# A change to a kernel

A Trainium2 kernel in Tile. Each change is traced through the code before it is run; then its result is given, and at the end why.

## The inputs

From the reference program:

~~~python
D_MODEL = 2048
BATCH = 1
SEQ = 256
DEPTH = 2
N_MIXERS = 2
HEAD_DIM = 128
EPS = 1e-6
FOX_HEADS = D_MODEL // HEAD_DIM
FOX_BLOCK = 128
DIL_PATTERNS = ((128, 1), (512, 4), (2048, 16))
N_GROUPS = len(DIL_PATTERNS)
DIL_SPAN = 128
DIL_HEADS = D_MODEL // (2 * HEAD_DIM)
DIL_V_DIM = D_MODEL // DIL_HEADS
ALIBI_MAX_EXP = 8.0
D_FF = 4 * D_MODEL
N_FOX_LAYERS = (DEPTH + 1) // 2
N_DIL_LAYERS = DEPTH // 2
kernel_name = "fox_dilated_hybrid_trunk"
_drawn_inputs = setup_inputs
def setup_inputs(seed: int = 0) -> dict:
    key = jax.random.key(seed)
    ks = jax.random.split(key, 16)
    D = D_MODEL
    nrm = lambda k, shape, fan_in: jax.random.normal(k, shape, jnp.float32) * fan_in ** -0.5
    x = jax.random.normal(ks[0], (BATCH, SEQ, D), jnp.float32)
    fox_qkv = nrm(ks[1], (N_FOX_LAYERS, D, 3 * FOX_HEADS * HEAD_DIM), D)
    fox_fg = 0.1 * nrm(ks[2], (N_FOX_LAYERS, D, FOX_HEADS), D)
    fox_w_in = jnp.concatenate([fox_qkv, fox_fg], axis=-1)
    fox_b_f = 3.0 + 0.1 * jax.random.normal(ks[3], (N_FOX_LAYERS, FOX_HEADS), jnp.float32)
    fox_q_gain = 1.0 + 0.02 * jax.random.normal(ks[4], (N_FOX_LAYERS, HEAD_DIM), jnp.float32)
    fox_k_gain = 1.0 + 0.02 * jax.random.normal(ks[5], (N_FOX_LAYERS, HEAD_DIM), jnp.float32)
    fox_w_out = nrm(ks[6], (N_FOX_LAYERS, FOX_HEADS * HEAD_DIM, D), FOX_HEADS * HEAD_DIM)
    dil_cols = 2 * N_GROUPS * DIL_HEADS * HEAD_DIM + DIL_HEADS * DIL_V_DIM
    dil_w_in = nrm(ks[7], (N_DIL_LAYERS, D, dil_cols), D)
    dil_q_gain = 1.0 + 0.02 * jax.random.normal(ks[8], (N_DIL_LAYERS, N_GROUPS, HEAD_DIM), jnp.float32)
    dil_k_gain = 1.0 + 0.02 * jax.random.normal(ks[9], (N_DIL_LAYERS, N_GROUPS, HEAD_DIM), jnp.float32)
    dil_w_out = nrm(ks[10], (N_DIL_LAYERS, DIL_HEADS * DIL_V_DIM, D), DIL_HEADS * DIL_V_DIM)
    mix_norm_g = 1.0 + 0.02 * jax.random.normal(ks[11], (DEPTH, D), jnp.float32)
    mlp_norm_g = 1.0 + 0.02 * jax.random.normal(ks[12], (DEPTH, D), jnp.float32)
    mlp_w_up = nrm(ks[13], (DEPTH, D, D_FF), D)
    mlp_w_down = nrm(ks[14], (DEPTH, D_FF, D), D_FF)
    return {"x": x, "fox_w_in": fox_w_in, "fox_b_f": fox_b_f, "fox_q_gain": fox_q_gain,
            "fox_k_gain": fox_k_gain, "fox_w_out": fox_w_out, "dil_w_in": dil_w_in,
            "dil_q_gain": dil_q_gain, "dil_k_gain": dil_k_gain, "dil_w_out": dil_w_out,
            "mix_norm_g": mix_norm_g, "mlp_norm_g": mlp_norm_g,
            "mlp_w_up": mlp_w_up, "mlp_w_down": mlp_w_down}
def setup_inputs(seed=0):
    import zlib
    import numpy as np
    out = dict(_drawn_inputs(seed))
    spreads = {}
    factors = {'fox_b_f': 23.272,
     'fox_q_gain': 8.0,
     'fox_k_gain': 8.0,
     'dil_q_gain': 8.0,
     'dil_k_gain': 8.0,
     'mix_norm_g': 4.687}
    for name, (base, spread) in spreads.items():
        noise = np.random.default_rng([zlib.crc32(name.encode()), seed]).standard_normal(out[name].shape)
        drawn = base * np.exp(spread * noise) if base else spread * noise
        out[name] = __import__('jax').numpy.asarray(drawn.astype(out[name].dtype))
    for name, factor in factors.items():
        out[name] = (out[name] * factor).astype(out[name].dtype)
    return out
~~~

## The kernel

This version passes the check below. Parts that the changes do not touch are left out, as marked.

~~~python
import math
from contextlib import ExitStack
import concourse.bass as bass
import concourse.tile as tile
from concourse import mybir
from concourse.masks import make_identity
from concourse._compat import with_exitstack
F32 = mybir.dt.float32
F32R = mybir.dt.float32r
I32 = mybir.dt.int32
AF = mybir.ActivationFunctionType
ALU = mybir.AluOpType
AX = mybir.AxisListType
PSUM = bass.MemoryType.PSUM
P = 128
D = 2048
S = 256
NT = S // P
NC = 512
NX = D // NC
KC = D // P
DFF = 4 * D
FH = 16
DH = 8
EPS = 1e-6
BIG = 1e30
SCALE = 128.0 ** -0.5
DILATION = (1, 4, 16)
SPAN = 128
N_SLOPES = 3 * DH
RAW_BUFS = 5
W_BUFS = 5
W_SUB = 2
RAW_SUB = 2
# ... lines 35 to 48 stand in the diff
        self.live = []
        self.done = set()
        self.running = False
        self.each_step = None
    def spawn(self, gen):
        self.live.append([self.now, None, gen])
        if not self.running:
            self._run()
    def _run(self):
        self.running = True
        for job in list(self.live):
            while job[0] <= self.now and (job[1] is None or job[1] in self.done):
                try:
                    got = next(job[2])
                except StopIteration:
                    self.live.remove(job)
                    break
                if isinstance(got, int):
                    job[0], job[1] = self.now + got, None
# ... lines 68 to 72 left out
    def tick(self):
        self.now += 1
        self._run()
        self.each_step()
    def need(self, key):
        tries = 0
        while key not in self.done:
            self.tick()
            tries += 1
            assert tries < 10000, key
@with_exitstack
def trunk(ctx: ExitStack, tc, x, fox_w_in, fox_b_f, fox_q_gain, fox_k_gain, fox_w_out, dil_w_in,
          dil_q_gain, dil_k_gain, dil_w_out, mix_norm_g, mlp_norm_g, mlp_w_up, mlp_w_down, out):
# ... lines 86 to 93 stand in the diff
        while at and traced[at - 1] is not pinned["last"]:
            at -= 1
        for i in traced[at:]:
            before = pinned.get(i.engine)
            if before is not None:
                tc.add_manual_dep(
                    i, before.name,
                    mybir.DependencyInfo(mybir.DependencyClass.NoSync, mybir.DependencyReason.DATA),
                    reason="in the order of the trace")
            pinned[i.engine] = i
        pinned["last"] = traced[-1]
    const = ctx.enter_context(tc.tile_pool(name="const", bufs=1))
    act = ctx.enter_context(tc.tile_pool(name="act", bufs=1))
    wpool = ctx.enter_context(tc.tile_pool(name="wpool", bufs=1))
# ... lines 108 to 114 stand in the diff
    pinned["last"] = nc.gpsimd.memset(warm, 0.0).ins
    jobs.each_step = pin
    ident = const.tile([P, P], F32, name="ident")
# ... lines 118 to 124 stand in the diff
        for _ in range(times):
            nc.tensor.matmul(spare, zeros[:, 0:P], zeros, start=True, stop=True)
    wake(7)
    gain = const.tile([P, 4 * KC + 8], F32, name="gain")
    MLP_G, FOX_G, DIL_G = 2 * KC + 8, 2 * KC, 2 * KC + 2
    def gain_rows(name, sources):
        rows = work.tile([2 * KC + 8, P], F32, tag="s", name=name, bufs=S_BUFS)
        at = 0
        for src in sources:
            nc.sync.dma_start(rows[at:at + src.shape[0], :], src)
            at += src.shape[0]
        return rows[0:at, :]
    def gain_columns(name, rows, at):
        n = rows.shape[0]
        ps = ps_tp.tile([P, 512], F32, tag="tp", name=f"ps_{name}")
        nc.tensor.transpose(ps[:, :n], rows, ident[:n, :n])
        nc.vector.tensor_copy(gain[:, at:at + n], ps[:, :n])
# ... lines 142 to 145 left out
    wfs = work.tile([P, KC, 2 * FH], F32R, tag="t1", name="wfs")
    tables = {}
    def distances():
        di = work.tile([P, 3 * P], I32, tag="s", name="di", bufs=S_BUFS)
# ... lines 150 to 152 left out
    def more_constants():
        yield 5
        wf = work.tile([P, KC, FH], F32, tag="t2", name="wf")
        nc.sync.dma_start(wf, fox_w_in[0][:, 3 * D:3 * D + FH].rearrange("(c p) n -> p c n", p=P))
        nc.sync.dma_start(bf, fox_b_f.to_broadcast([P, FH]))
        rows = gain_rows("g_rest", [fox_q_gain, fox_k_gain, dil_q_gain[0], dil_k_gain[0],
# ... lines 159 to 161 left out
        nc.scalar.copy(wfs[:, :, 0:FH], wf)
        nc.vector.tensor_sub(wfs[:, :, FH:2 * FH], wf, wfs[:, :, 0:FH].bitcast(F32))
        jobs.done.add("wf")
        yield 1
        gain_columns("g_rest", rows, FOX_G)
# ... lines 167 to 169 left out
        mask = work.tile([P, 3 * P], F32, tag="t0", name="mask")
# ... lines 171 to 174 left out
        jobs.done.add("mask")
    def dilation_tables():
        yield ("n1", "halves")
        di = distances()
        yield 4
        df = work.tile([P, 3 * P], F32, tag="s", name="df", bufs=S_BUFS)
        nc.vector.tensor_copy(df, di)
        for g, r in enumerate(DILATION):
            t = work.tile([P, 3 * P], F32, tag=f"t{g}", name=f"dist{g}")
            ok = work.tile([P, 3 * P], F32, tag="s", name=f"ok{g}", bufs=S_BUFS)
# ... lines 185 to 188 left out
            if r > 1:
                ri = work.tile([P, 3 * P], I32, tag="s", name=f"ri{g}", bufs=S_BUFS)
                nc.vector.tensor_scalar(ri, di, r - 1, None, ALU.bitwise_and)
                nc.vector.tensor_copy(t, ri)
                nc.vector.tensor_scalar(t, t, 0.0, None, ALU.is_equal)
                nc.vector.tensor_mul(ok, ok, t)
                yield 4
            nc.vector.tensor_mul(t, df, ok)
            nc.vector.tensor_scalar(ok, ok, -BIG, BIG, ALU.mult, ALU.add)
            nc.vector.tensor_add(t, t, ok)
            tables[g] = t
            jobs.done.add(("table", g))
            yield 4
# ... lines 202 to 215 stand in the diff
                add(w, (a * P, b * P), cols)
    def add_out(w):
        add_group(*((w, [(n * NC, NC)]) for n in range(3)), parts=OUT_PARTS)
        for n in range(3, NX):
            add(w, (0, D), [(n * NC, NC)])
    for j in range(4):
# ... lines 222 to 243 stand in the diff
    add_mlp(0)
    for q4 in range(4):
        heads = [[(c, 2 * P), (3 * DH * P + c, 2 * P)] for c in (g * DH * P + q4 * 2 * P for g in range(3))]
        value = [(6 * DH * P + q4 * NC, NC)]
        if q4 == 0:
            add_group((dil_w_in[0], value), (dil_w_in[0], heads[0]))
        for cols in heads[1:] if q4 == 0 else heads + [value]:
            add(dil_w_in[0], (0, D), cols)
    add_out(dil_w_out[0])
    add_mlp(1)
    issued = {}
    def move(dst, src):
        nc.sync.dma_start(dst, src)
# ... lines 257 to 277 stand in the diff
        i = state["split"]
        if i >= len(units):
            return
        hi = wpool.tile([P, W_SUB, NC], F32R, tag="wh", name=f"wh{i}", bufs=W_BUFS)
        lo = wpool.tile([P, W_SUB, NC], F32R, tag="wl", name=f"wl{i}", bufs=W_BUFS)
        splits.append((hi, lo))
        state["split"] += 1
        for part in parts:
            split_part(i, part)
# ... lines 287 to 330 stand in the diff
    def by_column(acc, apart=NC // 2):
        return acc.rearrange("p (b n h) -> p b h n", n=apart, h=2)
# ... lines 333 to 341 stand in the diff
            hi, lo = (in_turn(w[:, i, :]) for w in splits[used[0]])
            ah, al = lhs(k)
            for t in range(NT):
                tok = slice(t * P, (t + 1) * P)
                first, last = k == 0, k == KC - 1
# ... lines 347 to 365 stand in the diff
            for n, post in enumerate(posts):
                if a == 0:
                    banks.append(new(n))
                steps(banks[n], range(a, b))
                if b == KC:
                    jobs.spawn(post(banks[n]))
    def last_product(keys, lhs, ready):
        parts = [(0, slice(0, NC)), (1, slice(0, S)), (1, slice(S, NC))]
        acc = sums() + [ps_tp.tile([P, NC], F32, tag="tp", name="last")]
        begin = used[0]
        steps = [(k, x) for k in range(KC // 2) for x in range(len(parts))]
        steps += [(k, x) for x in range(len(parts)) for k in range(KC // 2, KC)]
        for k, x in steps:
            jobs.need(keys(k))
            t, cols = parts[x]
            hi, lo = (in_turn(w[:, k % W_SUB, :])[:, 0, cols.start // 2:cols.stop // 2, :]
                      for w in splits[begin + k // W_SUB])
            ah, al = lhs(k)
            tok = slice(t * P, (t + 1) * P)
            first, last = k == 0, k == KC - 1
            to = acc[x][:, 0:cols.stop - cols.start]
            nc.tensor.matmul(to, ah[:, tok], hi, start=first, stop=False)
            nc.tensor.matmul(to, ah[:, tok], lo, start=False, stop=False)
            nc.tensor.matmul(to, al[:, tok], hi, start=False, stop=last)
            if last:
                ready(to, t, cols)
            if k < KC // 2 and x == len(parts) - 1:
                if k % W_SUB == W_SUB - 1:
                    split()
                jobs.tick()
    hT = {}
    rstd = {}
    def norm_begin(tag):
        rstd[tag] = small.tile([P, NT], F32, tag="rstd", name=f"rstd_{tag}", bufs=2)
        hT[tag] = [None] * (KC // 2)
        return small.tile([P, NT, NX], F32, tag="ssp", name=f"ssp_{tag}", bufs=2)
    def transposed_by_dma(tag, col, n):
        tiles = []
        for t in range(NT):
            if tag != "n2" and n == 2:
                if t == 0:
                    both = work.tile([P, 3, 3 * P], F32, tag="sd", name=f"turned_{tag}_{n}", bufs=1)
                tile_ = both.rearrange("p a b -> p (a b)")[:, t * NC:(t + 1) * NC]
            else:
                tile_ = work.tile([P, NC], F32, tag="w", name=f"turned_{tag}_{n}_{t}", bufs=6)
            blocks = dram.tile([4, 32, 4, P], F32, tag="blocks", name=f"blocks_{tag}_{n}_{t}", bufs=4)
            nc.vector.transpose(tile_.rearrange("p (j b r) -> p b j r", j=4, b=4),
                                xt[n][:, t, :].rearrange("p (b j c) -> p b j c", j=4, c=32))
            for i in range(4):
                move(blocks[:, :, i, :].rearrange("j c x -> c j x"),
                     tile_[32 * i:32 * i + 32].rearrange("p (j x) -> p j x", j=4))
            tiles.append((tile_, blocks))
        yield 3
        for tile_, blocks in tiles:
            move(tile_, blocks.rearrange("j c i x -> (j c) (i x)"))
        yield 11 if n else 9
        for half in range(2):
            pr = n * 2 + half
            both = act.tile([P, 2, 2, S], F32R, tag="hT", name=f"hT_{tag}_{pr}", bufs=KC // 2)
            for i in range(2):
                gc = gain[:, col + pr * 2 + i:col + pr * 2 + i + 1]
                for t in range(NT):
                    src = tiles[t][0].rearrange("p (i b r) -> p b i r", i=4, b=4)[:, half * 2 + i]
                    hi, lo = (both[:, i, x, t * P:(t + 1) * P].rearrange("p (i r) -> p i r", i=4) for x in range(2))
                    nc.scalar.activation(hi, src, AF.Copy, scale=gc)
                    nc.vector.scalar_tensor_tensor(lo, src, gc, hi.bitcast(F32), ALU.mult, ALU.subtract)
            hT[tag][pr] = both
            jobs.done.add((tag, pr))
            yield 1
    def token_sums(tag):
        to = work.tile([P, 4, P], F32, tag="vw", name=f"room_{tag}", bufs=1)
        for pr in range(KC // 2):
            yield (tag, pr)
            yield clear(4)
            whole = hT[tag][pr]
            nc.vector.tensor_add(to.rearrange("p (i t) n -> p i (t n)", i=2), whole[:, :, 0, :].bitcast(F32),
                                 whole[:, :, 1, :].bitcast(F32))
            a12, a22, a11, a21 = (to[:, i, :] for i in range(4))
            nc.vector.tensor_add(a21, a21, a22)
            nc.vector.tensor_sub(a11, a11, a21)
            nc.vector.tensor_add(to[:, 0:2, :], to[:, 0:2, :], a11.unsqueeze(1).to_broadcast([P, 2, P]))
            yield 2
            hi, lo = (work.tile([P, 4, P], F32R, tag=SUM_TAGS[2 * pr + x], name=f"sums_{tag}_{pr}_{x}", bufs=1)
# ... lines 449 to 454 left out
    sumT = {}
    def norm_chain(tag, col, n, ssp, wait, later):
# ... lines 457 to 459 left out
        else:
            for half in range(2):
                pr = n * 2 + half
                both = act.tile([P, 2, 2, S], F32R, tag="hT", name=f"hT_{tag}_{pr}", bufs=KC // 2)
# ... lines 464 to 491 left out
    def lhs_h(tag):
        def get(k):
            both = hT[tag][k // 2]
            return both[:, k % 2, 0, :], both[:, k % 2, 1, :]
# ... lines 496 to 498 left out
    def qk_chain(acc, tag, key, parts):
# ... lines 500 to 513 left out
        for t in range(NT):
# ... lines 515 to 521 left out
            blocks = dram.tile([4, 32, 4, P], F32, tag="blocks", name=f"blocks_{key}_{t}", bufs=4)
# ... lines 523 to 532 left out
        for t in range(NT):
            subs = []
            for n, (c, nh, gcol, (whole, hi, lo)) in enumerate(parts):
                keys = hi.shape[2] == S
                src = qn[t].rearrange("p i (h r) -> p h i r", h=4)[:, c // P:c // P + nh]
                to = sq[0].rearrange("p (n i x) -> p n i x", n=2, i=2)[:, n] if t else whole
# ... lines 539 to 541 left out
                at = slice(t * P, (t + 1) * P) if keys else slice(0, P)
                a, b = (x[:, :, at].rearrange("p i (h n) -> p i h n", h=2) for x in (hi, lo))
                of = to.rearrange("p i (n h) -> p i h n" if keys else "p i (h n) -> p i h n", h=2)
# ... lines 545 to 550 left out
    def v_chain(acc, tag, key, dst):
        yield (tag, "rstd")
        whole, v_hi, v_lo = dst
        by_rstd = [rstd[tag][:, t:t + 1] for t in range(NT)]
        nc.scalar.activation(halves(v_hi), by_column(acc[0]), AF.Copy, scale=by_rstd[0])
        nc.scalar.activation(halves(whole), by_column(acc[1]), AF.Copy, scale=by_rstd[1])
# ... lines 557 to 563 left out
    def pv(pt_sb, vt, cols, o_hi, o_lo, name, apart):
        for i, c in enumerate(cols):
            if i:
                yield 1
            po = ps_sc.tile([P, 512], F32, tag="sc", name=f"po_{name}_{i}")
            whole, v_hi, v_lo = vt
# ... lines 570 to 574 left out
            hi, lo = (o.rearrange("p (b n) -> p b n", b=2) for o in (o_hi[i], o_lo[i]))
# ... lines 576 to 578 left out
    def p_turned(p, name, landing):
        turned = work.tile([P, 4, 3, 32], F32, tag="s", name=f"turned_{name}", bufs=S_BUFS)
        nc.vector.transpose(turned.rearrange("p j b r -> p b j r"), p.rearrange("p (b j c) -> p b j c", b=3, c=32))
        blocks = dram.tile([4, 32, 4, 3 * 32], F32, tag="pblocks", name=f"pblocks_{name}", bufs=4)
# ... lines 583 to 589 left out
    def p_split(turned, name):
        both = work.tile([P, 2, S], F32R, tag="pT", name=f"pT_{name}", bufs=1)
        p_hi, p_lo = both[:, 0], both[:, 1]
        first = turned.rearrange("p i b r -> p b i r")[:, 0:2]
        hi, lo = (x.rearrange("p (b i r) -> p b i r", b=2, i=4) for x in (p_hi, p_lo))
# ... lines 595 to 598 left out
    def heads_pairs(name, slot):
        whole = work.tile([P, 2, 2, P], F32, tag=f"qkw{slot}", name=f"{name}w", bufs=1)
# ... lines 601 to 603 left out
    def values(name):
        whole = work.tile([P, NC], F32, tag="vw", name=f"{name}w", bufs=1)
# ... lines 606 to 616 left out
    def gate(tag):
        pf = ps_sc.tile([2 * FH, 2 * S], F32, tag="sc", name="pf")
        for k in range(KC):
            both = hT[tag][k // 2][:, k % 2]
            nc.tensor.matmul(pf, wfs[:, k, :], both.rearrange("p x s -> p (x s)"), start=k == 0, stop=k == KC - 1)
        jobs.spawn(gate_chain(tag, pf))
    def gate_chain(tag, pf):
# ... lines 624 to 634 left out
        pft = ps_sc.tile([P, NT, 2 * FH], F32, tag="sc", name="pft")
# ... lines 636 to 642 left out
        neg = small.tile([P, NT, FH], F32, tag="g_n", name="g_n", bufs=1)
# ... lines 644 to 663 left out
        pc = ps_sc.tile([P, NT, FH], F32, tag="sc", name="pc")
# ... lines 665 to 669 left out
        pct = ps_sc.tile([FH, S], F32, tag="sc", name="pct")
# ... lines 671 to 677 left out
    def fox_head(j, hh, qT, kT, vt):
        h = 4 * j + hh
        at = ((3, 7, 12, 16) if j == 3 else (3, 8, 18, 22))[hh]
# ... lines 681 to 694 left out
        ps = ps_sc.tile([P, 512], F32, tag="sc", name=f"sc_f{h}")
# ... lines 696 to 714 left out
        turned = yield from p_turned(s, f"f{h}", 5 if j == 3 else 6)
        yield ("fv", j)
        pt_sb = yield from p_split(turned, f"f{h}")
        yield 2 if j == 3 or hh == 3 else 3
        if ("f", j) not in oT:
            oT["f", j] = tuple(
                act.tile([P, 4, S], F32R, tag=f"aT{x}", name=f"oTf{x}_{h}", bufs=KC // 4) for x in "hl")
        hi, lo = oT["f", j]
        yield from pv(pt_sb, vt, [hh * P], [hi[:, hh, :]], [lo[:, hh, :]], f"f{h}", int(j < 3))
        jobs.done.add(("of", h))
    def dil_head(q4, i, qTs, kTs, vt):
# ... lines 726 to 729 left out
        s = work.tile([P, 3, 3 * P], F32, tag="sd", name=f"sd{h}", bufs=1)
        for g in range(3):
            yield ("table", g)
            ps = ps_sc.tile([P, 512], F32, tag="sc", name=f"sc_d{h}_{g}")
# ... lines 734 to 741 left out
        spans = [slice(0, P), slice(P, 3 * P)]
# ... lines 743 to 750 left out
        p = work.tile([P, 3 * P], F32, tag="s", name=f"p_d{h}", bufs=S_BUFS)
# ... lines 752 to 755 left out
        turned = yield from p_turned(p, f"d{h}", 6 if q4 == 3 else 10)
        yield ("dv", q4)
        pt_sb = yield from p_split(turned, f"d{h}")
        yield 2 if q4 == 3 else 5
        if ("d", q4) not in oT:
            oT["d", q4] = tuple(
                act.tile([P, 4, S], F32R, tag=f"aT{x}", name=f"oTd{x}_{h}", bufs=KC // 4) for x in "hl")
        hi, lo = (x[:, 2 * i:2 * i + 2] for x in oT["d", q4])
        yield from pv(pt_sb, vt, [i * S, i * S + P], [hi[:, 0, :], hi[:, 1, :]], [lo[:, 0, :], lo[:, 1, :]], f"d{h}", int(q4 < 3))
        jobs.done.add(("od", h))
    def dilated(tag):
        for q4 in range(4):
            qTs, kTs = zip(*(heads_pairs(f"d{q4}_{g}", g) for g in range(3)))
# ... lines 769 to 774 left out
            if q4 == 0:
                in_group(lambda n: sums(), lambda acc, ks: product_steps(acc, keys_h(tag), lhs_h(tag), ks),
                         [value_post, heads_post(0)])
            for g in range(1 if q4 == 0 else 0, 3):
                product(keys_h(tag), lhs_h(tag), heads_post(g))
            for i in range(2):
                jobs.spawn(dil_head(q4, i, qTs, kTs, vt))
            if q4:
                product(keys_h(tag), lhs_h(tag), value_post)
    def add_chain(acc, n, then, ready, scale, late):
        yield scale and (scale, "rstd") or 0
        for t in range(NT):
            at = halves(xt[n][:, t, :])
            if late:
                for h in range(2):
                    of, bufs = ("bias", 2) if t == 0 else (("t0", "t2")[h], 1)
# ... lines 791 to 798 stand in the diff
            else:
                nc.vector.tensor_add(at, at, by_column(acc[t]))
            if ready is not None:
                ready(n, t)
        if then is not None:
            jobs.spawn(then(n))
        yield 0
    def final_add(n, tag):
        def ready(acc, t, cols):
            at = halves(xt[n][:, t, :])[:, 0, :, cols.start // 2:cols.stop // 2]
            sums = acc.rearrange("p (n h) -> p h n", h=2)
            nc.vector.scalar_tensor_tensor(at, sums, rstd[tag, 2][:, t:t + 1], at, ALU.mult, ALU.add)
            dst = out[0][t * P:(t + 1) * P, n * NC:(n + 1) * NC].rearrange("p (h n) -> p h n", h=2)
            (nc.scalar if cols.start else nc.sync).dma_start(dst[:, :, cols.start // 2:cols.stop // 2], at)
        return ready
    def out_proj(keys, lhs, then=None, ready=None, scale=None, group=0, parts=OUT_PARTS, late=False):
        posts = [lambda acc, n=n: add_chain(acc, n, then, ready, scale, late) for n in range(NX)]
        if group:
            in_group(lambda n: sums(*(() if n < 2 else (ps_sc, "sc") if scale else (ps_tp, "tp"))),
                     lambda acc, ks: product_steps(acc, keys(0), lhs, ks), posts[0:group], parts)
        for n in range(group, NX):
            if ready is not None and n == NX - 1:
                last_product(keys(n), lhs, final_add(n, scale))
            else:
                product(keys(n), lhs, posts[n])
    def store(n, t):
        nc.sync.dma_start(out[0][t * P:(t + 1) * P, n * NC:(n + 1) * NC], xt[n][:, t, :])
    def up_chain(acc, key, n, aT):
        yield 0
        rows = [work.tile([P, NC], F32, tag="w", name=f"a_{key}_{n}_{t}", bufs=6) for t in range(NT)]
        for t in range(NT):
            nc.scalar.activation(halves(rows[t]), by_column(acc[t]), AF.Relu)
# ... lines 831 to 866 stand in the diff
            nc.vector.tensor_sub(al, src, ah.bitcast(F32))
# ... lines 868 to 882 stand in the diff
        nc.vector.tensor_sub(c12, c12, p5)
        yield 1
# ... lines 885 to 936 stand in the diff
                    if n == NX - 1 and k:
# ... lines 938 to 946 stand in the diff
        ssp = norm_begin(tag)
# ... lines 948 to 954 stand in the diff
        hold(xt[n])
        nc.sync.dma_start(xt[n][:, :, lo:hi], xv[:, :, n * NC + lo:n * NC + hi])
    load_x(0, 0, P)
    mix_rows = gain_rows("g_mix", [mix_norm_g.rearrange(per_chunk, p=P)])
    load_x(0, P, 2 * P)
    nc.sync.dma_start(first_raw[:, 1, :], first_w[:, 1, :])
    load_x(0, 2 * P, NC)
    raws.append(first_raw)
    state["raw"] += 1
    load()
    issued["paced"] = True
    for what in (lambda: load_x(1), load, load, lambda: load_x(2), load):
        what()
    gain_columns("g_mix", mix_rows, 0)
    row_blocks = [slice(i, i + 1) for i in range(W_SUB)]
    split(())
    split_part(0, row_blocks[0])
    jobs.spawn(first(0))
    split_part(0, row_blocks[1])
    next_load()
    split(())
# ... lines 976 to 979 left out
    def opening():
# ... lines 981 to 984 left out
        split(row_blocks)
        yield 1
        split()
        for _ in range(5):
            yield 2
            split()
        yield 1
        del issued["opening"]
        while state["split"] - used[0] < W_BUFS:
            yield 4
            split()
    for n in range(1, NX):
        jobs.spawn(first(n))
    jobs.spawn(opening())
    jobs.spawn(more_constants())
    tag = "n0"
    for j in range(4):
        qT, kT = zip(*(heads_pairs(f"f{j}_{i}", i) for i in range(2)))
# ... lines 1003 to 1005 left out
        if j == 0:
            jobs.need("wf")
# ... lines 1008 to 1010 left out
        for hh in range(4):
            jobs.spawn(fox_head(j, hh, qT, kT, vt))
        product(keys_h(tag), lhs_h(tag), lambda acc: v_chain(acc, tag, ("fv", j), vt))
    out_proj(lambda n: lambda k: ("of", k),
             lambda k: (oT["f", k // 4][0][:, k % 4, :], oT["f", k // 4][1][:, k % 4, :]),
             normed("n1", MLP_G), group=3)
    jobs.spawn(dilation_tables())
    mlp("n1", then=normed("n2", KC))
    dilated("n2")
    out_proj(lambda n: lambda k: ("od", k // 2),
             lambda k: (oT["d", k // 4][0][:, k % 4, :], oT["d", k // 4][1][:, k % 4, :]),
             normed("n3", MLP_G + KC), group=3)
    mlp("n3", ready=store)
    while jobs.live:
        jobs.tick()
_INS = ["x", "fox_w_in", "fox_b_f", "fox_q_gain", "fox_k_gain", "fox_w_out", "dil_w_in", "dil_q_gain",
        "dil_k_gain", "dil_w_out", "mix_norm_g", "mlp_norm_g", "mlp_w_up", "mlp_w_down"]
_OUTS = [((1, 256, 2048), "float32")]
def kernel(**inputs):
# ... lines 1030 to 1032 left out
    from concourse import mybir as _mybir
    from concourse.bass_utils import run_bass_kernel_spmd as _run
    nc = _bacc.Bacc("TRN2", target_bir_lowering=False, num_devices=1)
    arrays, args = {}, []
    for name in _INS:
        a = _np.ascontiguousarray(inputs[name])
        arrays[f"in_{name}_dram"] = a
        args.append(nc.dram_tensor(f"in_{name}_dram", a.shape, _mybir.dt.from_np(a.dtype), kind="ExternalInput").ap())
    for i, (shape, dtype) in enumerate(_OUTS):
        dt = _mybir.dt.from_np(_np.dtype(dtype))
        args.append(nc.dram_tensor(f"out_{i}_dram", shape, dt, kind="ExternalOutput").ap())
# ... lines 1044 to 1048 left out
~~~

## The check

Each version is built for the chip and then run in the instruction-level simulator with its race detector on. The run must end, and the outputs must be finite and agree with the reference within bounds. A version can fail by a data race, a semaphore race, a deadlock, NaN or inf, wrong values, a read of memory that it has not written, or a refusal by the build. The simulator fills memory that was never written with NaN and refuses most reads of bytes that still belong to an earlier tile. Tile gives a tile its slot at its first write; tiles of one tag take their slots in the order in which the code first writes them, while other ready work may be reordered; a deadlock over slots is found when the kernel is built.

## Change 1, to the kernel above

~~~diff
--- before.py
+++ after.py
@@ -35,14 +35,29 @@
 PARTS = ((0, 12), (12, 16))
 OUT_PARTS = ((0, 12), (12, 14), (14, 16))
 S_BUFS = 5
-DOWN_PARTS = ((0, 8), (8, 16))
 LAST_DOWN_PARTS = ((0, 8), (8, 12), (12, 16))
 HC = NC // 2
-SEVEN = ((0, 0, 2, 5), (1, 0, 0, 4), (2, 0, 1, 0), (3, 0, 7, 6), (0, 1, 5, 3), (1, 1, 6, 2), (2, 1, 4, 1))
+PRODUCTS = (((0, 1, 5), (1, 0, 0)), ((2, 0, 1), (3, 1, 3)), ((4, 0, 2), (5, 1, 6)))
 SUM_TAGS = ("kh3", "kl3", "kh4", "kl4", "kh5", "kl5", "q0", "q1", "q2", "qkw0", "qkw1", "qkw2", "vh", "vl", "pT", "t1")
-BETWEEN = (-6, -5, -4, -2, 0, 1, 2, 3, 7, 8, 9, 10, 11, 12, 13, 15, 18, 19, 21, 22, 23, 24, 25, 26)
-FIRST_BETWEEN = (0, 1, 2, 3, 4, 5, 6, 8, 11, 12, 13, 14, 15, 16, 17, 18, 22, 23, 25, 26, 27, 28, 29, 30)
-LAST_BETWEEN = (-10, -9, -8, -6, -5, -4, -3, -1, 3, 4, 5, 6, 7, 8, 9, 11, 14, 15, 16, 17, 18, 19, 20, 22, 25, 27, 28, 30, 31, 32, 33, 35)
+WIDE = ((1, 0), (2, 0), (2, 2), (3, 0), (3, 2))
+WIDE_FROM = 17
+UP_ALONE = ((2, 3), (2, 3), (), ())
+def wide_slots():
+    todo = []
+    for b, n in WIDE:
+        todo += [(b, n, what, pr) for pr in range(KC // 2) for what in range(3)] + [None]
+        todo += [(b, n, 3, pr) for pr in range(0, KC // 2, 2)] + [None]
+    count = WIDE_FROM
+    while todo:
+        room = full = 2 if count % 8 == 7 else 1
+        while todo and room:
+            slot = todo.pop(0)
+            if slot is not None:
+                yield count, slot
+                room -= 1
+            elif room < full:
+                break
+        count += 1
 class Jobs:
     def __init__(self):
         self.now = 0
@@ -86,8 +101,9 @@
     nc = tc.nc
     jobs = Jobs()
     pinned = {}
+    shift = [0]
     def clear(steps):
-        return steps + (jobs.now + steps + 1) % 2
+        return steps + (jobs.now + steps + 1 + shift[0]) % 2
     def pin():
         traced = nc.cur_bb.bb.instructions
         at = len(traced)
@@ -108,7 +124,7 @@
     work = ctx.enter_context(tc.tile_pool(name="work", bufs=1))
     small = ctx.enter_context(tc.tile_pool(name="small", bufs=8))
     dram = ctx.enter_context(tc.tile_pool(name="dram", bufs=1, space=bass.MemoryType.DRAM))
-    ps_acc = ctx.enter_context(tc.tile_pool(name="ps_acc", bufs=4, space=PSUM))
+    ps_acc = ctx.enter_context(tc.tile_pool(name="ps_acc", bufs=2, space=PSUM))
     ps_tp = ctx.enter_context(tc.tile_pool(name="ps_tp", bufs=2, space=PSUM))
     ps_sc = ctx.enter_context(tc.tile_pool(name="ps_sc", bufs=2, space=PSUM))
     warm = small.tile([P, 1], F32, tag="warm", name="warm", bufs=1)
@@ -118,7 +134,7 @@
     make_identity(nc, ident)
     mhalf = const.tile([P, 8], F32, name="mhalf")
     nc.gpsimd.memset(mhalf, -0.5)
-    spare = ps_acc.tile([P, NC], F32, tag="acc", name="spare")
+    spare = ps_acc.tile([P, NC], F32, tag="acc0", name="spare")
     zeros = work.tile([P, NC], F32R, tag="w", name="zeros", bufs=6)
     nc.vector.memset(zeros.bitcast(F32), 0.0)
     def wake(times):
@@ -202,14 +218,33 @@
     plan = []
     units = []
     woven = {"count": 0, "due": {}, "do": None}
+    def pair_of(w, r, cols):
+        at, pieces = 0, []
+        for c, width in cols:
+            pieces.append(((slice(0, RAW_SUB), slice(at, at + width)),
+                           w[r:r + RAW_SUB * P, c:c + width].rearrange("(c p) n -> p c n", p=P)))
+            at += width
+        return pieces
     def add(w, rows, cols):
         for r in range(rows[0], rows[1], RAW_SUB * P):
             units.append((len(plan), "rows"))
-            plan.append((w, r, cols))
-            for at in woven["due"].get(woven["count"], ()):
-                units.extend(((len(plan), "quarters"), (len(plan), "sums")))
-                plan.append(at)
+            plan.append(pair_of(w, r, cols))
+            for slot in woven["due"].get(woven["count"], ()):
+                add_slot(*slot)
             woven["count"] += 1
+    def add_slot(w, c, what, pr):
+        r = pr * RAW_SUB * P
+        if what == 3:
+            units.append((len(plan), "rows"))
+            plan.append([((slice(0, RAW_SUB), slice(0, NC)),
+                          w[r:r + 2 * RAW_SUB * P, c:c + NC].rearrange("(c q p) n -> p c q n", p=P, q=RAW_SUB)[:, :, 0])])
+            return
+        if what == 0:
+            woven["at"] = len(plan)
+            for columns in ((NC, 0), (0, NC)):
+                plan.append([((k, slice(0, NC)), w[r + k * P:r + k * P + P, c + columns[k]:c + columns[k] + NC])
+                             for k in range(RAW_SUB)])
+        units.append((woven["at"], ("crossed", "differences", "sums")[what]))
     def add_group(*chunks, parts=PARTS):
         for a, b in parts:
             for w, cols in chunks:
@@ -222,22 +257,18 @@
         for part in range(3):
             add(fox_w_in[0], (0, D), [(part * D + j * NC, NC)])
     add_out(fox_w_out[0])
-    def in_halves():
-        for b in range(1, 4):
-            for i, at in enumerate((FIRST_BETWEEN, BETWEEN, LAST_BETWEEN)[b - 1]):
-                yield 40 * b - 8 + at, b, i // 8, i % 8
     def add_mlp(l):
         woven["count"] = 0
-        for at, b, n, pr in in_halves():
-            woven["due"].setdefault(at, []).append((mlp_w_up[l], pr * RAW_SUB * P, [(b * D + n * NC, NC)]))
+        for at, (b, n, what, pr) in wide_slots():
+            woven["due"].setdefault(at, []).append((mlp_w_up[l], b * D + n * NC, what, pr))
         for b in range(4):
             if b == 0:
                 add_group(*((mlp_w_up[l], [(n * NC, NC)]) for n in range(2)))
-            for n in ((2, 3), (3,), (3,), ())[b]:
+            for n in UP_ALONE[b]:
                 add(mlp_w_up[l], (0, D), [(b * D + n * NC, NC)])
             down = mlp_w_down[l][b * D:(b + 1) * D]
-            together = 3 if b == 3 else 2
-            add_group(*((down, [(n * NC, NC)]) for n in range(together)), parts=LAST_DOWN_PARTS if b == 3 else DOWN_PARTS)
+            together = 3 if b == 3 else 0
+            add_group(*((down, [(n * NC, NC)]) for n in range(together)), parts=LAST_DOWN_PARTS)
             for n in range(together, NX):
                 add(down, (0, D), [(n * NC, NC)])
         woven["due"] = {}
@@ -257,21 +288,17 @@
     def hold(whole):
         if "paced" in issued:
             nc.gpsimd.memset(whole, 0.0)
-    state = {"raw": 0, "split": 0}
+    state = {"raw": 0, "split": 0, "done": 0}
     raws, splits = [], []
     def load():
         i = state["raw"]
         if i >= len(plan):
             return
-        w, r, cols = plan[i]
         t = wpool.tile([P, RAW_SUB, NC], F32, tag="raw", name=f"raw{i}", bufs=RAW_BUFS)
-        at = 0
-        for c, width in cols:
-            src = w[r:r + RAW_SUB * P, c:c + width].rearrange("(c p) n -> p c n", p=P)
+        for (k, columns), src in plan[i]:
             hold(t)
-            for rows in [slice(k, k + 1) for k in range(RAW_SUB)] if i == 1 else [slice(0, RAW_SUB)]:
-                nc.sync.dma_start(t[:, rows, at:at + width], src[:, rows])
-            at += width
+            for rows in [slice(x, x + 1) for x in range(RAW_SUB)] if i == 1 else [None]:
+                nc.sync.dma_start(t[:, k if rows is None else rows, columns], src if rows is None else src[:, rows])
         raws.append(t)
         state["raw"] += 1
     def split(parts=(slice(0, W_SUB),)):
@@ -287,44 +314,25 @@
         if parts:
             next_load()
     def split_part(i, part):
-        nonlocal summing
         n, of = units[i]
         raw, (hi, lo) = raws[n], splits[i]
-        if of == "sums":
-            raw = quarters.pop()
-        if of == "quarters":
-            flat_hi, flat_lo, flat = (x.rearrange("p k n -> p (k n)")[:, 0:3 * HC] for x in (hi, lo, raw))
-            nc.scalar.copy(flat_hi, flat)
-            for _ in summing or sum_quarters(n):
-                pass
-            summing = None
-            nc.vector.tensor_sub(flat_lo, flat, flat_hi.bitcast(F32))
-            return
+        if of == "crossed":
+            sums_of[0] = work.tile([P, RAW_SUB, NC], F32, tag="sd", name=f"quarters{n}", bufs=1)
+            nc.vector.tensor_sub(sums_of[0], raw, raws[n + 1][:, 1, :].unsqueeze(1).to_broadcast([P, RAW_SUB, NC]))
+        elif of != "rows":
+            raw = sums_of[0]
         nc.scalar.copy(hi[:, part, :], raw[:, part, :])
-        coming = i + 1 < len(units) and units[i + 1][1] == "quarters"
-        if coming:
-            summing = sum_quarters(units[i + 1][0])
-            next(summing)
         nc.vector.tensor_sub(lo[:, part, :], raw[:, part, :], hi[:, part, :].bitcast(F32))
-        if coming:
-            next(summing)
-    quarters, summing = [], None
-    def sum_quarters(n):
-        raw = raws[n]
-        t = work.tile([P, 2, NC], F32, tag="sd", name=f"quarters{n}", bufs=1)
-        neg, c, d = t[:, 0, HC:NC], t[:, 1, 0:HC], t[:, 1, HC:NC]
-        nc.vector.tensor_sub(t[:, 0, :].rearrange("p (q n) -> p q n", q=2),
-                             raw.rearrange("p k n -> p (k n)")[:, HC:3 * HC].rearrange("p (q n) -> p q n", q=2),
-                             raw[:, 1, HC:NC].unsqueeze(1).to_broadcast([P, 2, HC]))
-        yield
-        nc.vector.tensor_add(c, raw[:, 0, HC:NC], neg)
-        yield
-        nc.vector.tensor_sub(d, raw[:, 0, 0:HC], c)
-        quarters.append(t)
+        if of == "differences":
+            nc.vector.tensor_add(raw[:, 0, :], raws[n][:, 0, :], raw[:, 1, :])
+            nc.vector.tensor_sub(raw[:, 1, :], raws[n + 1][:, 0, :], raw[:, 0, :])
+    sums_of, spent = [None], set()
     def next_load():
-        n = units[state["split"] - 1][0]
-        whole = state["split"] == len(units) or units[state["split"]][0] != n
-        if whole and state["raw"] == n + RAW_BUFS:
+        n, of = units[state["split"] - 1]
+        spent.update({"rows": (n,), "differences": (n, n + 1)}.get(of, ()))
+        while state["done"] in spent:
+            state["done"] += 1
+        while state["raw"] < min(len(plan), state["done"] + RAW_BUFS):
             load()
     def in_turn(w, apart=NC // 2):
         return w.rearrange("p (b h n) -> p b n h", n=apart, h=2)
@@ -333,9 +341,13 @@
     def halves(t, apart=NC // 2):
         return t.rearrange("p (b h n) -> p b h n", n=apart, h=2)
     used = [0]
-    def sums(pool=ps_acc, tag="acc"):
+    turn = {"next": 0, "only": None}
+    def sums(pool=ps_acc, tag=None):
+        if tag is None:
+            tag = f"acc{turn['next'] if turn['only'] is None else turn['only']}"
+            turn["next"] = 1 - turn["next"]
         return [pool.tile([P, NC], F32, tag=tag, name=f"acc{used[0]}_{t}") for t in range(NT)]
-    def product_steps(acc, keys, lhs, steps):
+    def product_steps(acc, keys, lhs, steps, post=None):
         for k in steps:
             jobs.need(keys(k))
             i = k % W_SUB
@@ -347,19 +359,23 @@
                 nc.tensor.matmul(acc[t], ah[:, tok], hi, start=first, stop=False)
                 nc.tensor.matmul(acc[t], ah[:, tok], lo, start=False, stop=False)
                 nc.tensor.matmul(acc[t], al[:, tok], hi, start=False, stop=last)
+            if post is not None and k == KC - 1:
+                jobs.spawn(post(acc))
             if i == W_SUB - 1:
                 used[0] += 1
                 if "opening" not in issued:
                     split()
             jobs.tick()
             if i == W_SUB - 1 and woven["do"]:
-                for what in woven["due"].get(woven["count"], ()):
-                    woven["do"](*what)
+                for slot in woven["due"].get(woven["count"], ()):
+                    woven["do"](*slot)
                 woven["count"] += 1
     def product(keys, lhs, post):
         acc = sums()
-        product_steps(acc, keys, lhs, range(KC))
-        jobs.spawn(post(acc))
+        at_once = turn["only"] is not None
+        product_steps(acc, keys, lhs, range(KC), post if at_once else None)
+        if not at_once:
+            jobs.spawn(post(acc))
     def in_group(new, steps, posts, parts=PARTS):
         banks = []
         for a, b in parts:
@@ -791,8 +807,6 @@
                     y = work.tile([P, HC], F32, tag=of, name=f"y_{scale}_{n}_{t}_{h}_{used[0]}", bufs=bufs)
                     nc.scalar.activation(y, by_column(acc[t])[:, 0, h, :], AF.Copy, scale=rstd[scale, 2][:, t:t + 1])
                     nc.gpsimd.dma_start(xt[n][:, t, h * HC:h * HC + HC], y, accum_op=ALU.add)
-                if t == 0:
-                    yield clear(1)
                 continue
             if scale:
                 nc.vector.scalar_tensor_tensor(at, by_column(acc[t]), rstd[scale, 2][:, t:t + 1], at, ALU.mult, ALU.add)
@@ -831,36 +845,36 @@
         yield clear(1)
         def squared(t):
             nc.scalar.activation(rows[t], rows[t], AF.Square)
-            return [rows[t]]
+            return rows[t]
         yield from turn_up(squared, key, n, aT)
-    def turn_up(squared, key, n, aT, free=None, then=None):
-        tiles = []
+    def turn_up(squared, key, n, aT, free=None, behind=None):
+        held = []
         for t in range(NT):
             a = squared(t)
             yield 1
             tile_ = work.tile([P, NC], F32, tag="w", name=f"turned_{key}_{n}_{t}", bufs=6)
-            blocks = dram.tile([4, 32, 4, P], F32, tag="blocks", name=f"blocks_{key}_{n}_{t}", bufs=4)
-            per = 4 // len(a)
-            for i, piece in enumerate(a):
-                nc.vector.transpose(tile_.rearrange("p (j b r) -> p b j r", j=4, b=4)[:, per * i:per * i + per],
-                                    piece.rearrange("p (b j c) -> p b j c", j=4, c=32))
+            blocks = dram.tile([4, 32, 4, P], F32, tag="held", name=f"held_{key}_{n}_{t}", bufs=16)
+            nc.vector.transpose(tile_.rearrange("p (j b r) -> p b j r", j=4, b=4),
+                                a.rearrange("p (b j c) -> p b j c", j=4, c=32))
             for i in range(4):
                 move(blocks[:, :, i, :].rearrange("j c x -> c j x"),
                      tile_[32 * i:32 * i + 32].rearrange("p (j x) -> p j x", j=4))
-            tiles.append((tile_, blocks))
+            held.append(blocks)
             yield 1
-        if then:
-            jobs.done.add(then)
-        for tile_, blocks in tiles:
-            yield 2
-            move(tile_, blocks.rearrange("j c i x -> (j c) (i x)"))
-        yield clear(6)
         if free:
             yield free
-            yield clear(0)
+        tiles = []
+        for t, blocks in enumerate(held):
+            yield 2
+            tiles.append(work.tile([P, NC], F32, tag="w", name=f"back_{key}_{n}_{t}", bufs=6))
+            move(tiles[t], blocks.rearrange("j c i x -> (j c) (i x)"))
+        yield clear(6)
+        if behind:
+            yield behind
         hi, lo = (act.tile([P, 4, S], F32R, tag=f"aT{x}", name=f"aT{x}_{key}_{n}", bufs=KC // 4) for x in "hl")
-        for t in range(NT):
-            src = tiles[t][0].rearrange("p (i b r) -> p b i r", i=4, b=4)
+        jobs.done.add((key, "room", n))
+        for t in range(NT):
+            src = tiles[t].rearrange("p (i b r) -> p b i r", i=4, b=4)
             ah, al = (x[:, :, t * P:(t + 1) * P].rearrange("p b (i r) -> p b i r", i=4) for x in (hi, lo))
             nc.scalar.copy(ah, src)
             yield 1
@@ -868,15 +882,16 @@
             yield 1
         aT[n] = (hi, lo)
         jobs.done.add((key, n))
-    def halves_chain(banks, key, n, aT, free, then):
+    def wide_chain(banks, tag, b, n, aT):
+        key = f"{tag}a{b}"
         yield 0
-        c = [[work.tile([P, HC], F32, tag="s", name=f"c_{key}_{n}_{t}_{i}", bufs=S_BUFS) for i in range(2)] for t in range(NT)]
-        (c11, c12), (c21, c22) = ([x.rearrange("p (h n) -> p h n", h=2) for x in both] for both in c)
-        p1, p2, p3, p4, p5, p6, p7 = (by_column(banks[b][:, HC * h:HC * h + HC], HC // 2)[:, 0] for b, h, _, _ in SEVEN)
-        nc.scalar.copy(c11, p1)
+        tiles = [work.tile([P, NC], F32, tag="w" if i != 1 else "vw", name=f"c_{key}_{n}_{i}", bufs=6 if i != 1 else 1)
+                 for i in range(3)]
+        c12, c21, c22 = (halves(x) for x in tiles)
+        p1, p3, p7, p5, p6, p4 = (by_column(x) for x in banks)
+        nc.scalar.copy(c12, p1)
         yield 1
-        nc.vector.tensor_sub(c12, c11, p6)
-        nc.vector.tensor_add(c11, p2, c11)
+        nc.vector.tensor_sub(c12, c12, p6)
         nc.vector.tensor_add(c21, p7, c12)
         yield 1
         nc.vector.tensor_sub(c22, c21, p5)
@@ -885,52 +900,63 @@
         nc.vector.tensor_add(c12, p3, c12)
         nc.vector.tensor_add(c21, p4, c21)
         yield clear(1)
-        def squared(t):
-            for x in c[t]:
+        def squared(*rows):
+            def of(t):
                 for f in (AF.Relu, AF.Square):
-                    nc.scalar.activation(x, x, f)
-            return c[t]
-        yield from turn_up(squared, key, n, aT, free, then)
-    def slice_steps(tag, banks, pr):
-        (bh, bl), (th, tl) = splits[used[0]:used[0] + 2]
-        for i, (bank, half, w, a) in enumerate(SEVEN):
-            hi, lo = (in_turn((t if w > 3 else x)[:, w % 4 // 2, HC * (w % 2):HC * (w % 2) + HC], HC // 2)[:, 0]
-                      for x, t in ((bh, th), (bl, tl)))
+                    nc.scalar.activation(rows[t], rows[t], f)
+                return rows[t]
+            return of
+        jobs.spawn(turn_up(squared(tiles[0], tiles[2]), key, n + 1, aT, (tag, "free", b - 1, n + 1), (key, "room", n)))
+        yield (key, "crossed", n)
+        first = work.tile([P, NC], F32, tag="w", name=f"c_{key}_{n}_3", bufs=6)
+        nc.scalar.activation(halves(first), p1, AF.Relu)
+        yield clear(1)
+        if (b, n) == WIDE[-1]:
+            jobs.done.add((tag, "halves"))
+        yield from turn_up(squared(first, tiles[1]), key, n, aT, (tag, "free", b - 1, n))
+    def slot_steps(tag, banks, what, pr):
+        hi, lo = splits[used[0]]
+        for bank, i, a, of in [(0, i, 4, pr + i) for i in range(2)] if what == 3 else [(*x, pr) for x in PRODUCTS[what]]:
+            wh, wl = (in_turn(w[:, i, :]) for w in (hi, lo))
             if a < 4:
-                ah, al = (x[:, a, :] for x in sumT[tag, pr])
+                ah, al = (x[:, a, :] for x in sumT[tag, of])
             else:
-                ah, al = (hT[tag][pr][:, a % 2, x, (a - 4) // 2 * P:((a - 4) // 2 + 1) * P] for x in range(2))
-            to = banks[bank][:, HC * half:HC * half + HC]
-            nc.tensor.matmul(to, ah, hi, start=pr == 0 and not half, stop=False, skip_group_check=True)
-            nc.tensor.matmul(to, ah, lo, start=False, stop=False, skip_group_check=True)
-            nc.tensor.matmul(to, al, hi, start=False, stop=pr == KC // 2 - 1, skip_group_check=True)
-            if i == 2 or i == 6:
-                used[0] += 1
-                split()
-                jobs.tick()
+                ah, al = (hT[tag][of][:, a % 2, x, (a - 4) // 2 * P:((a - 4) // 2 + 1) * P] for x in range(2))
+            alone = {"skip_group_check": bank == 0}
+            nc.tensor.matmul(banks[bank], ah, wh, start=what < 3 and of == 0, stop=False, **alone)
+            nc.tensor.matmul(banks[bank], ah, wl, start=False, stop=False, **alone)
+            nc.tensor.matmul(banks[bank], al, wh, start=False, stop=of == KC // 2 - 1, **alone)
+        used[0] += 1
+        split()
+        shift[0] ^= 1
+        jobs.tick()
     def mlp(tag, **after):
         aTs = [{} for b in range(4)]
         banks = []
-        def one(b, n, pr):
-            if pr == 0:
-                banks[:] = [pool.tile([P, NC], F32, tag=of, name=f"halves_{tag}_{b}_{n}_{i}")
-                            for pool, of in ((ps_tp, "tp"), (ps_sc, "sc")) for i in range(2)]
-            jobs.need(("sums", tag, pr))
-            slice_steps(tag, banks, pr)
-            if pr == KC // 2 - 1:
-                jobs.spawn(halves_chain(list(banks), f"{tag}a{b}", n, aTs[b], (tag, "free", b - 1, n),
-                                        (tag, "halves") if (b, n) == (3, 3) else None))
+        def one(b, n, what, pr):
+            if what == 0 and pr == 0:
+                banks[:] = [pool.tile([P, NC], F32, tag=of, name=f"wide_{tag}_{b}_{n}_{of}{i}")
+                            for pool, of in ((ps_tp, "tp"), (ps_sc, "sc"), (ps_acc, f"acc{1 - turn['only']}")) for i in range(2)]
+            if what < 3:
+                jobs.need(("sums", tag, pr))
+            slot_steps(tag, banks, what, pr)
+            if what == 2 and pr == KC // 2 - 1:
+                jobs.spawn(wide_chain(list(banks), tag, b, n, aTs[b]))
+            if what == 3 and pr == KC // 2 - 2:
+                jobs.done.add((f"{tag}a{b}", "crossed", n))
         jobs.spawn(token_sums(tag))
         woven.update(count=0, do=one, due={})
-        for at, *what in in_halves():
-            woven["due"].setdefault(at, []).append(what)
+        for at, slot in wide_slots():
+            woven["due"].setdefault(at, []).append(slot)
         for b in range(4):
             key = f"{tag}a{b}"
             aT = aTs[b]
             posts = [lambda acc, n=n, key=key, aT=aT: up_chain(acc, key, n, aT) for n in range(4)]
             if b == 0:
+                only = turn["next"]
                 in_group(lambda n: sums(), lambda acc, ks: product_steps(acc, keys_h(tag), lhs_h(tag), ks), posts[0:2])
-            for n in ((2, 3), (3,), (3,), ())[b]:
+                turn["only"] = only
+            for n in UP_ALONE[b]:
                 product(keys_h(tag), lhs_h(tag), posts[n])
             def chunks(n):
                 def at(k):
@@ -938,9 +964,11 @@
                         jobs.done.add((tag, "free", b, k // 4 - 1))
                     return key, k // 4
                 return at
+            if b == 3:
+                turn.update(next=turn["only"], only=None)
             out_proj(chunks,
                      lambda k: (aT[k // 4][0][:, k % 4, :], aT[k // 4][1][:, k % 4, :]),
-                     scale=tag, group=3 if b == 3 else 2, parts=LAST_DOWN_PARTS if b == 3 else DOWN_PARTS, **(after if b == 3 else {"late": True}))
+                     scale=tag, group=3 if b == 3 else 0, parts=LAST_DOWN_PARTS, **(after if b == 3 else {"late": True}))
             jobs.done.add((tag, "free", b, NX - 1))
         woven["do"] = None
     def normed(tag, col, wait=lambda n: 2, later=lambda n: 2):
@@ -948,7 +976,7 @@
         return lambda n: norm_chain(tag, col, n, ssp, wait(n), later(n))
     first = normed("n0", 0, lambda n: (0, 3, 5, 9)[n], lambda n: (13, 12, 9, 7)[n])
     first_raw = wpool.tile([P, RAW_SUB, NC], F32, tag="raw", name="raw0", bufs=RAW_BUFS)
-    first_w = plan[0][0][0:RAW_SUB * P, 0:NC].rearrange("(c p) n -> p c n", p=P)
+    first_w = fox_w_in[0][0:RAW_SUB * P, 0:NC].rearrange("(c p) n -> p c n", p=P)
     nc.scalar.dma_start(first_raw[:, 0, :], first_w[:, 0, :])
     nc.scalar.activation(warm, warm, AF.Exp)
     def load_x(n, lo=0, hi=NC):
~~~

### Trace

1. The hunks in order.
 - Constants: `SEVEN`, `BETWEEN` and `DOWN_PARTS` go; `PRODUCTS`, `WIDE`, `WIDE_FROM = 17`, `UP_ALONE` and the generator `wide_slots` come.
 - `clear` gains `shift[0]`.
 - `ps_acc` goes from bufs=4 on tag "acc" to bufs=2 on tags "acc0" and "acc1".
 - `plan` entries become lists of (destination slice, source) pairs; `add_slot` makes two "crossed" raws, three units on them, or one "rows" unit for kind 3.
 - `add_mlp`, `load`, `split_part` and `next_load` follow; `state["done"]` and `spent` are new; tag "sd" holds the differences.
 - `sums` alternates tags; `product_steps` may spawn the post early; `add_chain` loses a yield.
 - `turn_up` parks blocks in DRAM tag "held" (bufs=16) and reloads into new "w" tiles.
 - `wide_chain`, `slot_steps` and `mlp` are rewritten; `first_w` names `fox_w_in` directly.

2. PSUM banks. "acc0" ×2, "acc1" ×2, "tp" ×2 and "sc" ×2 make 8 banks of 2 KiB, which is exactly the 8 per partition in the Trainium skill's PSUM page. `spare` uses "acc0" with one slot and no reader. Space closes.

3. The slots' timetable. A half unit (b, n) has 8·3 = 24 slots plus 4 of kind 3, and 5 units give 140. From count 17 there are eight counts per 16 k-steps, with one slot each, or two when count % 8 == 7, so 9 slots per 8 counts. A `None` popped while room equals full costs nothing; popped after one slot of a two-slot count, it ends that count.
 Unit 1 has 24 slots from 17: counts 17–22 take 6, 23 takes 2 (8), 24–31 take 9 (17), 32–37 take 6 (23), 38 takes the 24th. At 39 the `None` pops free and two kind-3 slots go; 40 and 41 take the other two. Unit 2 starts at 42.
 From 42: 42–46 5, 47 2 (7), 48–55 16, 56–62 23, 63: one slot (24), then `None` breaks. 64–67 carry kind 3. Unit 3 (2,2) from 68: 68–70 3, 71 2 (5), 72–79 14, 80–87 23, 88 24; 89–92 kind 3. Unit 4 (3,0) from 93: 93, 94, 95×2 (4), 96–103 13, 104–111 22, 112, 113 (24); 114–117 kind 3. Unit 5 (3,2) from 118: 118, 119×2 (3), 120–127 12, 128–135 21, 136–138 (24); 139–142 kind 3.

4. Total counts. A product is 8 counts. Up b=0: n=0,1 grouped (16) plus 2,3 (16) = 32; down b=0: 32, ends 64. Up b=1: n = 2,3 (16), to 80; down to 112. Up b=2: (), down 112–144. Up b=3: (), down 144–176. All slots end at 142, before down b=3 takes ps_tp or ps_sc. The plan and the run count the same way: `add` emits due slots after each pair, and `product_steps` does after each odd k. Do the unit orders match? `split` order is `units` order, and `slot_steps` takes `splits[used[0]]` after `used[0] += 1`, so yes.

5. Deadlines. Down b=1 (80–112) needs aT of b=1 n=0 first; unit 1's products end at 41, well before. b=2: n=0 and 1 from unit 2 (end 67), n=2 and 3 from unit 3 (end 92), used from 112. b=3: unit 4 (117) and unit 5 (142), used from 144. Down b=3 has group parts (0,8), (8,12), (12,16): k=8..15 comes from unit 5, and its k=8 lies at 144 + 3·4 = 156. `jobs.need` ticks until ready anyway.

6. Do the seven products give a correct Winograd form? From `token_sums`: a12 = index 0, a22 = 1, a11 = 2, a21 = 3. a21' = A21+A22 (S1) at 3; a11' = A11−S1 = −S2 at 2; then a12' = A12 + A11 − S1 (= A12 − S2 = S4) at 0, and a22' = A22 + A11 − S1 = A11 − A21 (S3) at 1. Here "A1x" is token half 0, and whether hT k is 0/1 for the inner half follows `a % 2` and `(a-4)//2`: a=4 is A11, 5 is A12, 6 is A21, 7 is A22, provided the sums' elements agree: `to` index is (i t), so 0 = (i0,t0)? `to` receives whole[hi]+whole[lo] in order i,t: index 0 = (inner 0, token 0) = A11, 1 = (inner 0, token 1) = A21, 2 = (inner 1, token 0) = A12, 3 = A22. The names a12, a22, a11, a21 then relabel the inner halves: inner 0 is "x2" and inner 1 is "x1". Thus in the code's naming a=4 (inner 0, token 0) is A12, a=5 (inner 1, token 0) is A11, 6 is A22, 7 is A21. Weight rows swap alike: raw row 0 is B2x and row 1 is B1x.

7. Weights. First raw: columns (NC, 0): row k=0 with columns at c+NC, row k=1 at c: raw n = [B22, B11]. Second raw, (0, NC): raw n+1 = [B21, B12]. "crossed" writes sums = raw − raw[n+1][:,1] = [B22−B12, B11−B12], and splits raw n itself = [B22, B11]. "differences" splits [B22−B12, B11−B12], then sets sums[0] = B22 + (B11−B12) = T2 with T1 = B12−B11, and sums[1] = B21 − T2 = −T4. "sums" splits [T2, B21−T2].
 `PRODUCTS[0]` = (bank 0, i=1, a=5): A11·B11 = p1; (bank 1, i=0, a=0): S4·B22 = p3. `PRODUCTS[1]`: (bank 2, 0, a=1): S3·(B22−B12) = p7; (bank 3, 1, a=3): S1·(B11−B12) = −S1T1 = p5. `PRODUCTS[2]`: (bank 4, 0, a=2): (−S2)·T2 = p6; (bank 5, 1, a=6): A22·(B21−T2) = p4.
 Kind 3: bank 0, a=4: A12·B21, whose row is inner 0 at column c, added to p1 for C11.
 The chain: c12 = p1 − p6 = p1 + S2T2 = U2. c21 = p7 + U2 = U3. c22 = c21 − p5 = U3 + S1T1 = C22. The omitted operation between is unchanged: c12 = c12 − p5 = U2 + S1T1; c12 = p3 + c12 = C12; c21 = p4 + c21 = U3 − A22(T2−B21) = C21. All agree with Winograd. C12 is the column half n+1, token 0; tiles[0] = C12, tiles[2] = C22 go to n+1; C11 and C21 (tiles[1]) go to n.

8. Kind 3 source: `w[r:r+512, c:c+NC].rearrange("(c q p) n -> p c q n")[:, :, 0]` picks 128-row blocks 0 and 2 of r = pr·256, that is inner half 0 of pr and pr+1. `slot_steps` uses `pr + i` and a=4, inner 0. Correct. Row bounds: pr=6 gives 1536+512 = 2048, in range.

9. Bank 0 accumulation. Kind 0 with pr=0 has start; pr=7 puts stop=True. Then `wide_chain` reads p1 mid-way, and kind 3 continues with start False; bits remain set because no other start touches that bank. pr=7 gives `of + i == 7` stop on the last. `skip_group_check` covers bank 0. Could the kind-3 matmuls overwrite p1 before `nc.scalar.copy(c12, p1)` is traced? The spawn at what=2, pr=7 comes after `jobs.tick()` inside `slot_steps`. `yield 0` passes at once, since `job[0] <= now`, so the copy is traced at spawn when `running` is False. The next slot follows it, so WAR is kept. The next slot in the same count: `break` on `None` prevents it at count 63. Product 1 is read only once before; good.

10. Bank rotation: the six banks need "acc{1-only}" while ordinary products use only `acc{only}`. `only = turn["next"]` is taken before `in_group`, whose two `sums()` calls use `only`, then 1−only. The first wide unit at count 17 falls inside up n=2 of b=0 (counts 16–23), after both posts spawn; its tiles wait for the readers of the group's second sum, the up chains. Product n=2 takes acc{only}, waiting for post 0. Reads there precede it by trace: `up_chain` has `yield 0` then both Relu, with no key awaited. Are they traced before the next first write? Yes, at spawn.

11. Reuse of acc{only} by consecutive products: the post is spawned at k = 15 before the tick, so reads are traced before the next product's matmuls. `add_chain` starts with `yield (scale, "rstd")`; if that key were late, the reads could be traced after the next product's write, which could deadlock. Is it set by the first down product at count 32? `rstd` is set in left-out lines of the norm chain. The last norm job is likely done before down: the first up product already needs all hT, and down comes only at count 32. Within `add_chain` with late=True the removed `yield clear(1)` means both t's reads are traced at once, before the next product. That is exactly what the two-slot rotation needs.
 The tags: t=0 uses "bias" with 2 slots, t=1 uses "t0" and "t2" with 1 slot. These hold dist tables in the "n1" MLP: `dilation_tables` yields on ("n1","halves"), set at (3,2) end, around count 142. Down b=2 ends at 144 and its last `add_chain` takes "t0" and "t2" after that.12. Raws. Five slots. After "crossed" on (n, n+1), a rows unit n+2 is split, giving `spent` = n+2, with `done` still n; raws up to n+4 exist. "differences" spends both and `done` jumps to n+3. `load` n+5 to n+7 follow their slots' last traced reads. `sums_of` (tag "sd", one slot) gets a new tile only at the next "crossed", after the "sums" unit. `hold(t)` inside the piece loop would zero an earlier piece while "paced"; the two-piece `heads` plan already passes this loop form unaltered, and those loads come long after the opening. Where "paced" is cleared is left out.

13. Correction to step 11: what is the exact order on "t0"? Unit 5's crossed key is set after the slot of count 142. The chain resumes at k=14's tick, writes `first`, and `yield clear(1)` ends at k=15's tick at the earliest. The last late post is spawned before that tick, so both `y` writes on "t0" and "t2" are traced before ("n1","halves") and before any table. Closed, by one tick.

14. "w" has 6 slots; can more be live? Worst is unit 5, with tick 0 at the start of count 138. Free(2,0) gives back tiles at 3 and 5, released by 13 and 15; the wide chain writes tiles[0] at 3 and tiles[2] at about 5; free(2,1) gives backs at 9 and 11. Turned tiles come at 8–9 and 10–11; a row is dropped at each. At 9: 2+1+2+1 = 6; at 11: 2+2+1+1 = 6. Count 113: unit 3's n=3 backs at 22 and 24 and n=2's last at 26–27 meet tiles at 25 and 27, at most 5. No seventh.

15. "aTh"/"aTl" hold 4: each wide half waits for `(tag, "free", b-1, n)`, set while the last down product moves past that chunk, and "room" keeps n before n+1. In "held" at most 8 blocks wait (units 2 and 3). No wait on `free` holds a "w" tile, since `tiles` is made after it. No cycle appears.

16. Forecast: a pass. The riskiest new access is the mid-group read of bank 0 followed by kind-3 accumulation; `nc.scalar.copy(c12, p1)` is traced at the spawn, before the next slot, and the Trainium skill's PSUM page allows a synchronised read of a partial sum mid-group. The slot tags "w" and "t0" are tight but fit; the left-out lines leave some doubt, with a slot deadlock the likeliest miss.

Verdict before the run: it passes the check (chance of passing: 77 in 100).

### Result

The version passed the check. It also gave the right result on a Trainium2 chip.

## Why change 1 passed

A near version deadlocked:

~~~text
DeadlockException: Deadlock detected!
Tile turned_n1a3_3_0_8947 (needed by I-8949, InstStreamTranspose from kernel.py::857) is waiting for a slot of tag 'w' of pool 'work' (bufs=6); all of that tag's slots are held by back_n1a3_0_0_8869, back_n1a3_0_1_8895, back_n1a3_1_0_8945, c_n1a3_2_0_8871, c_n1a3_2_1_8872, c_n1a3_2_2_8873.
Tile acc412_0_9063 (needed by I-9065, InstMatmult from kernel.py::359) is waiting for a slot of tag 'acc1' of pool 'ps_acc' (bufs=2); all of that tag's slots are held by acc397_0_8779, acc397_1_8780.
If the tiles on a line above must be live at the same time, raise bufs= for their tag or give some of them another tag.
[cut]
~~~

From that version to this one:

~~~diff
--- before.py
+++ after.py
@@ -886,5 +886,6 @@
         key = f"{tag}a{b}"
         yield 0
-        tiles = [work.tile([P, NC], F32, tag="w", name=f"c_{key}_{n}_{i}", bufs=6) for i in range(3)]
+        tiles = [work.tile([P, NC], F32, tag="w" if i != 1 else "vw", name=f"c_{key}_{n}_{i}", bufs=6 if i != 1 else 1)
+                 for i in range(3)]
         c12, c21, c22 = (halves(x) for x in tiles)
         p1, p3, p7, p5, p6, p4 = (by_column(x) for x in banks)
~~~

The place it could most easily have broken is tag `"w"` (6 slots) in the last wide half, `b`=3, `n`=2. There the backs of the half before it overlap this half's `c` tiles. The line that keeps it right is `tag="w" if i != 1 else "vw"`.

The near version put all three `c` tiles in `"w"`. Its message lists six holders: `back_n1a3_0_0`, `back_n1a3_0_1`, `back_n1a3_1_0` and the three `c_n1a3_2_*`. `turned_n1a3_3_0` would be a seventh. Tile gives slots in traced order, and the reads that free the backs are traced after that transpose (`yield clear(6)`), where `pin` keeps each engine in the order of the trace. The tile `c_n1a3_2_0` is read by the waiting transpose itself and `c_n1a3_2_2` after it; `c_n1a3_2_1` has its last read in the later `n`=2 `turn_up`. So no slot can come free.

With `c_n1a3_2_1` in `"vw"`, five holders plus the turned tile make exactly six. `"vw"` has one slot, whose earlier users in this MLP are `room_{tag}` and the middle tiles of the earlier halves. `token_sums` finishes before the first half ends, and each middle tile is last read soon after its half's kind-3 slots.

The `acc412_0` wait on `"acc1"` in the message is likely a consequence of the first wait. The deciding rule, slot at first write in code order, comes from the check's description; the full slots come from the message.

The trace in hindsight. The forecast was right. Step 14 decided it: "At 9: 2+1+2+1 = 6" is the message's holder list less `c_n1a3_2_1`, plus the turned tile. It never examined `"vw"`.

Step 12: "`done` jumps to n+3" is not general. At count 23 one count carries "crossed" and "differences" with no rows unit between, so `done` reaches n+2 there.

Step 7: "The omitted operation" is false; `nc.vector.tensor_sub(c12, c12, p5)` is printed.

Step 9: "pr=7 gives `of + i == 7`" misreads the code. In kind 3 the last `pr` is 6, and `of` is already `pr + i`, so the stop comes at `of` = 7 with `i` = 1; the conclusion holds.

Step 11's `rstd` and step 12's "paced" rested on left-out lines, as did step 14's ticks in part. Step 15 passed over that `yield behind`, its "room" wait, does hold back tiles in `"w"`. The pass settles these doubts in the simulator, and the chip run gave the right result.

To carry over. When a change makes job chains overlap on one slot tag, list the live tiles at each first write in traced order, including tiles whose last read sits in a chain spawned later, and check the tag that takes the overflow as well.
